# A change to a kernel

A Trainium2 kernel in Tile. Each change is traced through the code before it is run; then its result is given, and at the end why.

## The inputs

From the reference program:

~~~python
D_MODEL = 2048
BATCH = 1
SEQ = 256
DEPTH = 2
HEAD_DIM = 64
RWKV_HEADS = 16
NSA_HEADS = 16
D_RWKV = RWKV_HEADS * HEAD_DIM
D_NSA = NSA_HEADS * HEAD_DIM
D_MIX = D_RWKV + D_NSA
DECAY_LORA = 96
AAA_LORA = 96
MV_LORA = 64
GATE_LORA = 256
GN_EPS = 64e-5
NSA_KV_HEADS = 4
NSA_KV = NSA_KV_HEADS * HEAD_DIM
CMP_BLOCK = 32
CMP_STRIDE = 16
CMP_HIDDEN = 256
SEL_BLOCK = 64
N_SELECT = 8
WINDOW = 512
Q_BLOCK = 128
ROPE_THETA = 10000.0
NEG = -1e30
FORCE = 1e4
D_FF = 4 * D_MODEL
LN_EPS = 1e-5
DN_ALPHA = (2 * DEPTH) ** 0.25
DN_BETA = (8 * DEPTH) ** -0.25
RWKV_COLS = 3 * D_RWKV + DECAY_LORA + AAA_LORA + GATE_LORA
NSA_COLS = D_NSA + 6 * NSA_KV + 3 * NSA_HEADS
IN_COLS = RWKV_COLS + NSA_COLS
kernel_name = "hymba_rwkv7_nsa_deepnorm_adaln"
_drawn_inputs = setup_inputs
def setup_inputs(seed: int = 0) -> dict:
    key = jax.random.key(seed)
    keys = iter(jax.random.split(key, 40))
    nrm = lambda shape, s: jax.random.normal(next(keys), shape, jnp.float32) * s
    unif = lambda shape, lo, hi: jax.random.uniform(next(keys), shape, jnp.float32, lo, hi)
    L, D = DEPTH, D_MODEL
    return {
        "x": nrm((BATCH, SEQ, D), 1.0),
        "c": nrm((BATCH, D), 1.0),
        "w_ada": nrm((L, D, 6 * D), 0.2 * D ** -0.5),
        "b_ada": nrm((L, 6 * D), 0.02),
        "w_in": nrm((L, D, IN_COLS), D ** -0.5),
        "rwkv_mu": unif((L, RWKV_COLS), 0.0, 1.0),
        "rwkv_w0": unif((L, D_RWKV), -6.5, -1.5),
        "rwkv_w2": nrm((L, DECAY_LORA, D_RWKV), 0.5 * DECAY_LORA ** -0.5),
        "rwkv_a0": nrm((L, D_RWKV), 0.1),
        "rwkv_a2": nrm((L, AAA_LORA, D_RWKV), 0.5 * AAA_LORA ** -0.5),
        "rwkv_g2": nrm((L, GATE_LORA, D_RWKV), GATE_LORA ** -0.5),
        "rwkv_k_k": 0.85 + nrm((L, D_RWKV), 0.05),
        "rwkv_k_a": 1.0 + nrm((L, D_RWKV), 0.05),
        "rwkv_r_k": nrm((L, RWKV_HEADS, HEAD_DIM), 0.1),
        "rwkv_lnx_g": 1.0 + nrm((L, D_RWKV), 0.05),
        "rwkv_lnx_b": nrm((L, D_RWKV), 0.02),
        "rwkv_v0": nrm((L - 1, D_RWKV), 0.1),
        "rwkv_v1": nrm((L - 1, D_RWKV, MV_LORA), D_RWKV ** -0.5),
        "rwkv_v2": nrm((L - 1, MV_LORA, D_RWKV), 0.5 * MV_LORA ** -0.5),
        "nsa_cmp_pos": nrm((L, 2, CMP_BLOCK, HEAD_DIM), 0.1),
        "nsa_cmp_w1": nrm((L, 2, CMP_BLOCK * HEAD_DIM, CMP_HIDDEN), (CMP_BLOCK * HEAD_DIM) ** -0.5),
        "nsa_cmp_w2": nrm((L, 2, CMP_HIDDEN, HEAD_DIM), CMP_HIDDEN ** -0.5),
        "w_out": nrm((L, D_MIX, D), DN_BETA * D_MIX ** -0.5),
        "ln1_g": 1.0 + nrm((L, D), 0.05),
        "ln1_b": nrm((L, D), 0.02),
        "mlp_w1": nrm((L, D, D_FF), D ** -0.5),
        "mlp_w2": nrm((L, D_FF, D), DN_BETA * D_FF ** -0.5),
        "ln2_g": 1.0 + nrm((L, D), 0.05),
        "ln2_b": nrm((L, D), 0.02),
    }
def setup_inputs(seed=0):
    import zlib
    import numpy as np
    out = dict(_drawn_inputs(seed))
    spreads = {}
    factors = {'rwkv_w2': 8.0,
     'rwkv_a0': 6.341,
     'rwkv_k_k': 6.233,
     'rwkv_k_a': 5.112,
     'rwkv_lnx_g': 5.844,
     'rwkv_lnx_b': 8.0,
     'rwkv_v0': 8.0,
     'nsa_cmp_pos': 5.565}
    for name, (base, spread) in spreads.items():
        noise = np.random.default_rng([zlib.crc32(name.encode()), seed]).standard_normal(out[name].shape)
        drawn = base * np.exp(spread * noise) if base else spread * noise
        out[name] = __import__('jax').numpy.asarray(drawn.astype(out[name].dtype))
    for name, factor in factors.items():
        out[name] = (out[name] * factor).astype(out[name].dtype)
    return out
~~~

## The kernel

This version passes the check below. Parts that the changes do not touch are left out, as marked.

~~~python
import math
from contextlib import ExitStack, nullcontext
import numpy as np
import concourse.bacc as bacc
import concourse.bass as bass
import concourse.tile as tile
from concourse import mybir
from concourse.bass_utils import run_bass_kernel_spmd
FT = mybir.dt.float32
FR = mybir.dt.float32r
I32 = mybir.dt.int32
AF = mybir.ActivationFunctionType
OP = mybir.AluOpType
PSUM = bass.MemoryType.PSUM
D, T, NL, FF = 2048, 256, 2, 8192
ALPHA = float((2 * NL) ** 0.25)
LN_EPS, GN_EPS = 1e-5, 64e-5
NEG = -1e30
NC_CMP = 15
NS = 20
G1 = 7
LAM = -0.5 * math.exp(-0.5)
KORD = [0, 1, 2, 3, 8, 9, 10, 11, 12, 13, 14, 15, 4, 5, 6, 7]
PAIRS = [(4 * (2 * (j // 4)) + j % 4, 4 * (2 * (j // 4) + 1) + j % 4) for j in range(8)]
VOFF, _o = {}, 0
for _n, _w in (("bada", 96), ("mu", 28), ("w0", 8), ("a0", 8), ("kk", 8), ("ka", 8), ("rk", 8), ("lg", 8), ("lb", 8),
               ("v0", 8), ("l1g", 16), ("l1b", 16), ("l2g", 16), ("l2b", 16)):
    VOFF[_n] = (_o, _w)
    _o += _w
NV = _o
# ... lines 31 to 36 left out
NCST = _o
def constants():
    f = np.float32
    c = np.zeros((128, NCST), f)
    def put(n, v):
        o, w = COFF[n]
        c[:, o:o + w] = v
# ... lines 44 to 57 left out
    put("cos", np.tile(np.cos(ang).T, (4, 1)))
    put("sin", np.tile(np.sin(ang).T, (4, 1)))
# ... lines 60 to 72 left out
    put("o2048", f(1.0 / 2048))
    return c
def lay_out(a):
    f = np.float32
# ... lines 77 to 85 left out
    RW, NB = 3520, 3520 + 1024
# ... lines 87 to 90 left out
    order += list(range(2048, 3072))
    rk = lambda p: list(range(p * 128, p * 128 + 128)) + list(range(1024 + p * 128, 1024 + p * 128 + 128))
    order += [i for p in range(4) for i in rk(p)]
    for i in (0, 1, 2, 4):
        order += list(range(NB + i * 256, NB + i * 256 + 256))
    order += [i for p in range(4, 8) for i in rk(p)]
    order += list(range(NB + 768, NB + 1024)) + list(range(NB + 1280, NB + 1536))
    for j in range(8):
        for h in PAIRS[j]:
            order += list(range(RW + h * 64, RW + h * 64 + 64))
    order = np.array(order)
    assert len(order) == 6144
    w = np.concatenate([a["w_in"], np.zeros((NL, D, 1), f)], 2)[:, :, order]
    def normal(w):
        l, k, n = w.shape
        return w.reshape(l, k // 1024, 8, 128, n // 128, 128).transpose(0, 4, 1, 3, 2, 5).reshape(l, -1, 128, 1024)
    def kout(w, g):
        l, k, n = w.shape
        return w.reshape(l, k // (128 * g), g, 128, n).transpose(0, 1, 3, 2, 4).reshape(l, -1, 128, g * n)
    w0 = w[:1, :, :NS * 128].reshape(1, 8, 2, 128, NS // 4, 2, 256).transpose(0, 1, 4, 3, 5, 2, 6).reshape(1, -1, 128, 1024)
    win = [np.concatenate([w0, normal(w[:1, :, NS * 128:4608])], 1),
# ... lines 112 to 115 left out
    w = a["w_out"][:, np.array(rows)].reshape(NL, 16, 128, D)[:, KORD].reshape(NL, D, D)
    out["wout"] = np.concatenate([np.concatenate([normal(w[:1, :, :1024]), kout(w[1:, :, :1024], 1)], 0), normal(w[..., 1024:])], 1)
    w = a["mlp_w1"]
    out["w1"] = np.concatenate([kout(w[..., :1024], 1), normal(w[..., 1024:])], 1)
    w = a["mlp_w2"]
    out["w2"] = np.concatenate([normal(w[:, g * 2048:(g + 1) * 2048]) for g in range(4)], 1)
    ch = lambda v: v.reshape(NL, -1, 128).transpose(0, 2, 1)
    vec = np.zeros((NL, 128, NV), f)
    def put(n, v, l=slice(None)):
        o, wd = VOFF[n]
        vec[l, :, o:o + wd] = v
    put("bada", ch(a["b_ada"]))
    rcols = np.concatenate([order[:2560], order[3584:4608]])
    mu = np.concatenate([a["rwkv_mu"], np.zeros((NL, 6128 - 3520 + 1), f)], 1)[:, rcols]
    put("mu", ch(mu))
    for n, s in (("w0", "w0"), ("a0", "a0"), ("kk", "k_k"), ("ka", "k_a"), ("rk", "r_k"), ("lg", "lnx_g"), ("lb", "lnx_b")):
        put(n, ch(a["rwkv_" + s].reshape(NL, -1)))
    put("v0", a["rwkv_v0"].reshape(8, 128).T, 1)
    for n, s in (("l1g", "ln1_g"), ("l1b", "ln1_b"), ("l2g", "ln2_g"), ("l2b", "ln2_b")):
        put(n, ch(a[s]))
    out["vec"] = vec
    out["cst"] = constants()
    wa2 = np.stack([a["rwkv_w2"].reshape(NL, 96, 8, 128), a["rwkv_a2"].reshape(NL, 96, 8, 128)], 3)
    out["wa2"] = np.ascontiguousarray(wa2.transpose(0, 2, 1, 3, 4)).reshape(NL, 8, 96, 256)
    out["g2"] = np.ascontiguousarray(a["rwkv_g2"].reshape(NL, 2, 128, 8, 128).transpose(0, 3, 2, 1, 4)).reshape(NL, 8, 128, 256)
    out["v1"] = np.ascontiguousarray(a["rwkv_v1"].reshape(8, 128, 64).transpose(1, 0, 2)).reshape(128, 512)
    out["v2"] = np.ascontiguousarray(a["rwkv_v2"].reshape(64, 1024))
    out["cw1"] = np.ascontiguousarray(a["nsa_cmp_w1"].reshape(NL, 2, 4, 4, 128, 256).transpose(0, 1, 2, 4, 3, 5)).reshape(NL, 2, 4, 128, 1024)
    out["cw2"] = np.ascontiguousarray(a["nsa_cmp_w2"].reshape(NL, 2, 2, 128, 64).transpose(0, 3, 1, 2, 4)).reshape(NL, 128, 256)
    pos = a["nsa_cmp_pos"].reshape(NL, 2, 16, 2, 64).transpose(0, 4, 1, 3, 2).reshape(NL, 64, 64)
    out["pos"] = np.concatenate([pos, pos], 1)
    return {k: np.ascontiguousarray(v, dtype=f) for k, v in out.items()}
def tile_trunk(tc, ap, outT, dbg=None):
    nc = tc.nc
    V, A, G, PE, SY = nc.vector, nc.scalar, nc.gpsimd, nc.tensor, nc.sync
    with ExitStack() as ctx:
        sb = ctx.enter_context(tc.tile_pool(name="sb", bufs=1))
        psp = ctx.enter_context(tc.tile_pool(name="psp", bufs=1, space=PSUM))
        drp = ctx.enter_context(tc.tile_pool(name="drp", bufs=1, space=bass.MemoryType.DRAM))
        BUFS = {"S": 52, "OG": 4, "wf": 5, "wh": 4, "wl": 4, "UR": 8, "TM": 8, "BK": 8, "SV": 2, "QB": 2, "ZV": 2, "Us": 2, "rk": 4, "sh": 2,
                "loa": 1, "loc": 1, "sm": 1, "pc": 2, "tya": 6, "tyc": 6, "tyn": 8,}
        def st(tag, shape, dt=FT, name=None):
            if dbg is not None:
                dbg.setdefault("_sz", {})
                dbg["_sz"][tag] = max(dbg["_sz"].get(tag, 0), int(np.prod(shape[1:])) * 4 * BUFS.get(tag, 1))
            return sb.tile(shape, dt, name=name or tag, tag=tag, bufs=BUFS.get(tag, 1))
        def slab(dt=FT, name="slab"):
            return st("S", [128, T], dt, name)
        def mx(th, shape, name="mx"):
            return psp.tile(shape, FT, name=name, tag="mx" + th, bufs=1 if th in "mn" else 2)
        def accb(shape, name="acc", tag="acc"):
            return psp.tile(shape, FT, name=name, tag=tag, bufs=2)
        def tiny(th, n, dt=FT):
            return st("ty" + th, [128, n], dt)
        cst = st("cst", [128, NCST])
        SY.dma_start(cst, ap["cst"])
        cs = lambda n: cst[:, COFF[n][0]:COFF[n][0] + COFF[n][1]]
        ident = cs("ident")
        Dt = st("Dt", [128, 32, 32])
        G.memset(Dt, 0.0)
        ax_d = drp.tile([128, 16, T], FT, name="ax_d")
        v_d = [drp.tile([128, 8, T], FT, name=f"v_d{l}") for l in range(NL)]
        def mm(o, l, r, start=True, stop=True):
            return PE.matmul(o, l, r, start=start, stop=stop, skip_group_check=True)
        def dump(name, t):
            if dbg and name in dbg:
                SY.dma_start(dbg[name], t)
        def split(hi_src, lo_src=None):
            hi, lo = slab(FR, "hi"), slab(FR, "lo")
            A.copy(hi, hi_src)
            V.tensor_sub(lo, lo_src if lo_src is not None else hi_src, hi.bitcast(FT))
            return hi, lo
        def unit(src):
            wf = st("wf", [128, 1024])
            SY.dma_start(wf, src)
            out = []
            for i in range(2):
                wh, wl = st("wh", [128, 512], FR), st("wl", [128, 512], FR)
                s = slice(i * 512, i * 512 + 512)
                with tc.high_priority(1000000):
                    A.copy(wh, wf[:, s])
                    V.tensor_sub(wl, wf[:, s], wh.bitcast(FT))
                out.append((wh, wl))
            def part(o, n=128):
                s = slice(o % 512, o % 512 + n)
                return out[o // 512][0][:, s], out[o // 512][1][:, s]
            return part
        def mm3(o, w, x, first, last):
            (wh, wl), (xh, xl) = w, x
            mm(o, wh, xh, first, False)
            mm(o, wl, xh, False, False)
            mm(o, wh, xl, False, last)
        fill, done, count = [None], [0], [0]
        def block(src, u0, xs, evict, rot=False, prio=500000):
            bank = accb([128, 2, T])
            acc = bank[:, 0]
            for u in range(2):
                w = unit(src[u0 + u])
                for k in range(8):
                    mm3(acc, w(k * 128), xs[u * 8 + k], u + k == 0, u * 8 + k == 15)
                if fill[0]:
                    fill[0](1)
                count[0] += 1
            with tc.high_priority(prio):
                evict(acc, bank[:, 1]) if rot else evict(acc)
        def kouter(src, u0, xs, evict):
            accs = [accb([128, 2, T], tag=t) for t in ("acc", "acc", "mxc", "mxc")]
            for kt in range(16):
                w = unit(src[u0 + kt])
                for b in range(8):
                    mm3(accs[b // 2][:, b % 2], w(b * 128), xs[kt], kt == 0 and b % 2 == 0, kt == 15)
            with tc.high_priority(500000):
                for b in range(8):
                    evict(b, accs[b // 2][:, b % 2])
        def start(src, hs, ahead, sums):
            lead = (x for g in range(1, 8) for x in ahead(g))
            n, steps, off = 0, 0, 1
            for g in range(8):
                for j, s in enumerate(sums):
                    if j % 2 == 0:
                        w = unit(src[g * len(sums) // 2 + j // 2])
                    bank = accb([128, 2, T], tag=("acc", "mxc", "mxa")[j % 3])
                    for k in range(2):
                        for i in range(2):
                            mm3(bank[:, i], w(j % 2 * 512 + k * 256 + i * 128), hs[2 * g + k], k + i == 0, k == 1)
                            n += 1
                            while steps < off + n // len(sums):
                                next(lead, None)
                                steps += 1
# ... lines 245 to 247 left out
                        else:
                            V.tensor_add(s, s, bank)
        def rsqrt(y, v, t):
            V.tensor_scalar(y.bitcast(I32), v.bitcast(I32), -0.5, 1597463007.0, op0=OP.mult, op1=OP.add)
            for _ in range(3):
                V.tensor_mul(t, y, y)
                V.scalar_tensor_tensor(t, t, -0.5, v, op0=OP.mult, op1=OP.mult)
                V.scalar_tensor_tensor(y, t, 1.5, y, op0=OP.add, op1=OP.mult)
        def head_rsqrt(th, sq, ind, floor):
            tp = mx(th, [128, 2, 2], "tp")
            for i in range(2):
                mm(tp[:, i], sq[:, i * 128:i * 128 + 128], ind)
            v, y, t = tiny(th, 4), tiny(th, 4), tiny(th, 4)
            V.tensor_scalar(v, tp.rearrange("p a b -> p (a b)"), floor, None, op0=OP.max)
            rsqrt(y, v, t)
            ex = st("ex" + th, [128, 4, 64])
            V.tensor_copy(ex, y[:, :, None].to_broadcast([128, 4, 64]))
            b = mx(th, [128, T], "rb")
            for i in range(2):
                PE.transpose(b[:, i * 128:i * 128 + 128], ex[:, 2 * i:2 * i + 2].rearrange("p a b -> p (a b)"), ident)
            return b
        vecs, mods, modh = [], [], st("modh", [128, 96])
        for l in range(NL):
            v = st(f"vec{l}", [128, NV])
            SY.dma_start(v, ap["vec"][l])
            vecs.append(v)
            mods.append((st(f"mod{l}", [128, 96]), modh))
        def vc(l, n, i=None, w=1):
            o, wd = VOFF[n]
            return vecs[l][:, o:o + wd] if i is None else vecs[l][:, o + i:o + i + w]
        def cond_half(h, after):
            cb, th = st("SV", [128, 1024], name="cond"), st("QB", [128, 1024], name="condt")
            src = ap["c"]
            SY.dma_start(cb, bass.AP(tensor=src.tensor, offset=src.offset + h * 1024, ap=[[0, 128], [1, 1024]]))
            A.activation(th, cb, AF.Tanh, scale=0.5)
            with tc.issue_after(after):
                V.scalar_tensor_tensor(cb, th, 1.0, cb, op0=OP.add, op1=OP.mult)
            return cb
        gate = [None]
        def ada(l, b, h, cb):
            wa = st("QB", [128, 1024], name="wa")
            SY.dma_start(wa, ap["wada"][l, b, :, h * 1024:h * 1024 + 1024])
            mod, half = mods[l]
            init = vc(l, "bada", b) if h == 0 else half[:, b:b + 1]
            dst = (half if h == 0 else mod)[:, b:b + 1]
            with tc.issue_after(gate[0]) if gate[0] else nullcontext():
                V.tensor_tensor_reduce(wa, wa, cb, 0.5, init, OP.mult, OP.add, dst)
        MODG = {n: i * 16 for i, n in enumerate(("sh_m", "sc_m", "gt_m", "sh_f", "sc_f", "gt_f"))}
        def md(l, n, i=0, w=16):
            return mods[l][0][:, MODG[n] + i:MODG[n] + i + w]
        cT, cTt = st("cT", [128, 16]), tiny("n", 16)
        SY.dma_start(cT, ap["cT"])
        A.activation(cTt, cT, AF.Tanh, scale=0.5)
        V.scalar_tensor_tensor(cT, cTt, 1.0, cT, op0=OP.add, op1=OP.mult)
        V.tensor_scalar(cT, cT, 0.5, None, op0=OP.mult)
        one_sc = st("osc0", [128, 16])
        hs = []
        def ada_pe(src, u0, dst, bank, tag, n, gs):
            gv = bank([128, 512], "gv")
            for q in range(4):
                ws = []
                for u in range(4 * q // n, 4 * (q + 1) // n):
                    w = st(tag, [128, n, 512], name="wap")
                    part = src[u0 + u * n // 2].rearrange("p (a b) -> p a b", a=2)
                    SY.dma_start(w, part if n == 2 else part[:, u % 2:u % 2 + 1])
                    ws += [w[:, k] for k in range(n)]
                def part_mm(c):
                    kt = 4 * q + c
                    return mm(gv[c * 32:c * 32 + 32], cT[:, kt:kt + 1].to_broadcast([128, 32]), ws[c], q == 0, q == 3).ins
                with tc.issue_after(part_mm(3)), tc.high_priority(3000000):
                    for c in range(3):
                        part_mm(c)
                yield
            w = 512 // len(gs)
            for i, g in enumerate(gs):
                gs[i] = st(g, [128, w], name="gs")
                A.copy(gs[i], gv[:, i * w:i * w + w])
            gt = gv.rearrange("p (a b) -> p a b", a=4)
            for i in range(4):
                PE.transpose(gt[:, i], gs[i * 128 // w][:, i * 128 % w:i * 128 % w + 128], ident)
            V.tensor_reduce(dst, gt[:, :, 0:128:32], axis=mybir.AxisListType.X, op=OP.add)
        def first(g):
            m4 = tiny("n", 4)
            yield from ada_pe(ap["wad0"], 8 * g, m4, lambda *a: mx("nm"[g % 2], *a), "UR", 1, ["QN"])
            xs = []
            for kt in (2 * g, 2 * g + 1):
                xs.append(st("BK", [128, T], name="xin"))
                SY.dma_start(xs[-1], ap["xT"][:, kt])
            with tc.high_priority(2000000):
                operands(g, m4, xs)
        def operands(g, m4, xs):
            ks = slice(2 * g, 2 * g + 2)
            V.tensor_add(md(0, "sh_m")[:, ks], m4[:, 0:2], vc(0, "bada", MODG["sh_m"] + 2 * g, 2))
            V.tensor_add(md(0, "sc_m")[:, ks], m4[:, 2:4], vc(0, "bada", MODG["sc_m"] + 2 * g, 2))
            V.tensor_scalar(one_sc[:, ks], md(0, "sc_m")[:, ks], 1.0, None, op0=OP.add)
            for kt, x in zip((2 * g, 2 * g + 1), xs):
                hi, lo, h = slab(FR, "hhi"), slab(FR, "hlo"), st("sh", [128, T + 1], name="h")
                A.activation(hi, x, AF.Identity, bias=md(0, "sh_m", kt, 1), scale=one_sc[:, kt:kt + 1])
                V.tensor_scalar(h[:, :T], x, one_sc[:, kt:kt + 1], md(0, "sh_m", kt, 1), op0=OP.mult, op1=OP.add)
                V.tensor_sub(lo, h[:, :T], hi.bitcast(FT))
                hs.append((hi, lo))
        for l in range(NL):
            dv = st(f"dv", [128, 28 + 8 * 5], name="dv")
# ... lines 351 to 356 left out
            def shifted(acc, b, dst):
                t = st("sh", [128, T + 1], name="sht")
                G.memset(t[:, 0:1], 0.0)
                A.mul(t[:, 1:T + 1], acc, vc(l, "mu", b))
                V.scalar_tensor_tensor(dst, acc, omu[:, b:b + 1], t[:, 0:T], op0=OP.mult, op1=OP.add)
            lora, vT, rkt = {}, [None] * 8, {}
            def ev0(b, acc):
                t = st(f"lx{b}", [128, T]) if b < 4 else slab(name="vT") if b < 12 else st("rk", [128, T])
                shifted(acc, b, t)
                if b < 4:
                    lora[b] = t
                elif b < 12:
                    vT[b - 4] = t
                else:
                    rkt[b - 12] = t
            if l == 0:
                with tc.manual_schedule(engines={PE.engine}):
                    for _ in first(0):
                        pass
                    sums = [st("TM", [128, 2, T], name="sum") for _ in range(6)]
                    pair = st("SV", [128, 2, 2, T], name="sum")
                    sums += [pair[:, 0], pair[:, 1]] + [st("TM", [128, 2, T], name="sum") for _ in range(2)]
                    start(win, hs, first, sums)
                for b in range(16):
# ... lines 381 to 396 left out
            if l > 0:
                v1 = st("QB", [128, 8, 64], name="v1")
                v2 = st("QB", [64, 1024], name="v2")
                SY.dma_start(v2, ap["v2"])
                SY.dma_start(v1, ap["v1"].rearrange("p (a b) -> p a b", a=8))
# ... lines 402 to 406 left out
                for p in range(8):
                    vf = st("BK", [128, T], name="vf")
                    SY.dma_start(vf, v_d[0][:, p])
                    z = mx("nm"[p % 2], [128, T], "pv2")
# ... lines 411 to 420 left out
            def rwkv_a(pi, p, r, k, H):
                vt = slab(name="vt")
                SY.dma_start(vt, v_d[l][:, pi])
                wa = st("loa", [96, 256], name="wa2")
                SY.dma_start(wa, ap["wa2"][l, pi])
                zw, za = mx("a", [128, T], "zw"), mx("a", [128, T], "za")
                mm(zw, wa[:, 0:128], lora[0][0:96])
                mm(za, wa[:, 128:256], lora[1][0:96])
                th, cum, P = st("a1", [128, T]), st("a2", [128, T]), st("a3", [128, 4, 65])
                Pi = th
# ... lines 431 to 454 left out
                A.copy(bk[64:128, :, 2], bk[64:128, :, 0])
                V.scalar_tensor_tensor(sq, r, vc(l, "rk", pi), kp, op0=OP.mult, op1=OP.mult)
                halves = [(slice(h * 64, h * 64 + 64), slice(64 - h * 64, 128 - h * 64)) for h in range(2)]
                mts = [mx("a", [128, 4, 128], "mt") for h in range(2)]
                for h, (me, ot) in enumerate(halves):
                    ur, tm = st("UR", [128, 4, 128]), st("TM", [128, 4, 128])
                    H["UR"][p][h], H["TM"][p][h] = ur, tm
                    G.memset(tm, 0.0)
                    V.tensor_mul(ur[me, :, 0:64], c4(kkn)[me], P[me, :, 0:64])
                    V.tensor_mul(ur[me, :, 64:128], c4(r)[me], P[me, :, 1:65])
                for c in range(4):
                    for h, (me, ot) in enumerate(halves):
                        mm(mts[h][:, c], bk[me, c, h:h + 2].rearrange("p a b -> p (a b)"), H["UR"][p][h][me, c])
                for h, (me, ot) in enumerate(halves):
                    ur, tm, mt = H["UR"][p][h], H["TM"][p][h], mts[h]
                    rm = cs("rmask")
                    V.tensor_mul(ur[ot], mt[ot], rm[ot, None, :].to_broadcast([64, 4, 128]))
# ... lines 472 to 478 left out
                    for c in range(4):
                        PE.transpose(tp[:, c], bk[me, c, h:h + 2].rearrange("p a b -> p (a b)"), ident[me, me])
                    bt = st("BK", [128, 4, 64])
                    H["BK"][p][h] = bt
                    A.copy(bt, tp)
                vp = mx("a", [64, 4, 2, 64], "vp")
                for c in range(4):
                    mm(vp[:, c].rearrange("p a b -> p (a b)"), vt[:, c * 64:c * 64 + 64], cs("cent"))
                A.copy(H["SV"][0][64:128, p], vp[:, :, 0])
                A.copy(H["SV"][1][0:64, p], vp[:, :, 1])
                bp = mx("a", [128, T], "bonus")
                mm(bp, cs("bones"), sq)
                V.tensor_mul(vt, bp, vt)
                H["bv"][p] = vt
            def rwkv_b(H):
                Mu, Tt = st("QB", [128, 32, 32], name="Mu"), st("QB", [128, 32, 32], name="Tt")
                V.transpose(Mu.rearrange("p a b -> p (a b)"), Dt.rearrange("p a b -> p (a b)"))
                G.memset(Tt, 0.0)
                G.memset(Tt.rearrange("p a b -> p (a b)")[:, 0:1024:33], 1.0)
                tmp = st("Sc", [128, 256], name="fs")
                for j in range(31):
# ... lines 500 to 503 left out
                    V.tensor_sub(Tt[:, j + 1:32, 0:w], Tt[:, j + 1:32, 0:w], x)
                O1 = st("QB", [128, 32, 32], name="O1")
                V.transpose(O1.rearrange("p u t -> p t u"), Tt)
                for h in range(2):
                    for q in range(2):
                        r0 = h * 64 + q * 32
                        for p in range(4):
                            (A.copy if q == 0 else V.tensor_copy)(H["TM"][p][h][r0:r0 + 32, :, q * 32:q * 32 + 32],
                                                                 O1[r0:r0 + 32, p * 4:p * 4 + 4])
                O2 = st("QB", [128, 32, 32], name="O2")
                V.transpose(O2.rearrange("p u c -> p c u"), Tt.rearrange("p i c -> p c i"))
                for h in range(2):
                    q0, q1 = h * 64, h * 64 + 32
                    hp = mx("c", [128, 4, 4, 32], "hp")
                    for p in range(4):
                        for c in range(4):
                            mm(hp[q1:q1 + 32, p, c], H["TM"][p][h][q0:q0 + 32, c, 32:64], O2[q0:q0 + 32, p * 4 + c])
                    hsb = st("QB", [128, 4, 4, 32], name="hsb")
                    A.copy(hsb[q1:q1 + 32], hp[q1:q1 + 32])
                    xp = mx("c", [128, 4, 4, 32], "xp")
                    for p in range(4):
                        for c in range(4):
                            mm(xp[q0:q0 + 32, p, c], hsb[q1:q1 + 32, p, c], H["TM"][p][h][q1:q1 + 32, c, 32:64])
                    for p in range(4):
                        A.mul(H["TM"][p][h][q0:q0 + 32, :, 32:64], xp[q0:q0 + 32, p], -1.0)
            def rwkv_c(H):
                SV = H["SV"]
                og = H["og"] = [st("OG", [128, T], name="og") for _ in range(4)]
                Sc = st("Sc", [128, 4, 64])
                G.memset(Sc, 0.0)
                for h in range(2):
                    G.memset(SV[h][h * 64:h * 64 + 64, :, 0], 0.0)
                for c in range(4):
                    up = mx("c", [128, 4, 64], "up")
                    for p in range(4):
                        for h in range(2):
                            mm(up[h * 64:h * 64 + 64, p], H["UR"][p][h][:, c, 0:64], SV[h][:, p, c])
                    us = st("Us", [128, 4, 64])
                    A.copy(us, up)
                    zp = mx("c", [128, 4, 64], "zp")
                    for p in range(4):
                        for h in range(2):
                            mm(zp[h * 64:h * 64 + 64, p], H["TM"][p][h][:, c, 0:64], us[:, p])
                    ZV = [st(f"ZV", [128, 4, 64]) for _ in range(2)]
                    for h in range(2):
                        me, ot = slice(h * 64, h * 64 + 64), slice(64 - h * 64, 128 - h * 64)
                        G.tensor_copy(ZV[h][ot], SV[h][ot, :, c])
                        if h == 0:
                            A.mul(ZV[h][me], zp[me], -1.0)
                        else:
                            V.tensor_scalar(ZV[h][me], zp[me], -1.0, None, op0=OP.mult)
                    if c < 3:
                        sp = mx("c", [128, 4, 64], "sp")
                        for p in range(4):
                            for h in range(2):
                                mm(sp[h * 64:h * 64 + 64, p], H["BK"][p][h][:, c], ZV[h][:, p])
                        t = st("Us", [128, 4, 64], name="snew")
                        V.tensor_add(t, sp, Sc)
# ... lines 562 to 601 left out
            def half_in(half):
                H = {"UR": [[None] * 2 for _ in range(4)], "TM": [[None] * 2 for _ in range(4)], "BK": [[None] * 2 for _ in range(4)],
# ... lines 604 to 615 left out
            def half_out(half, H):
                rwkv_b(H)
                rwkv_c(H)
                rwkv_out(H, half)
            def mid_ada(g):
                m4 = st("m4", [128, 4])
                if g < G1:
                    yield from ada_pe(ap["wad1"], 8 * g, m4, lambda *a: mx("m", *a), "wf", 2, ["S", "S"])
                else:
                    yield from ada_pe(ap["wad1"], 8 * g, m4, lambda *a: mx("c", *a), "UR", 1, ["QN"])
                o = 32 + 4 * g
                V.tensor_add(mods[0][0][:, o:o + 4], m4, vc(0, "bada", o, 4))
            ada_gen = (x for g in range(12 if l == 0 else 0) for x in mid_ada(g))
            def extra(n):
                for _ in range(n):
                    next(ada_gen, None)
                    done[0] += 1
            def spread(n):
                want[0] += 4 * G1 / (72 - 2 * NS)
                while done[0] < min(int(want[0]), 4 * G1):
                    extra(1)
# ... lines 637 to 639 left out
            def rope(acc, rp, dst):
                x = st("n1", [128, T], name="rx")
                A.copy(x, acc)
                mm(rp, cs("rot"), x, False, True)
                V.tensor_mul(x, x, cs("cos"))
                s = st("n2", [128, T], name="rsn")
                V.tensor_mul(s, rp, cs("sin"))
                V.tensor_add(dst, x, s)
# ... lines 648 to 662 left out
            def compress_in(kv):
                kcp = st("QN", [128, 16, 4, 16], name="kcp")
                G.memset(kcp[:, :, :, NC_CMP:16], 0.0)
                for g in range(4):
                    rows = slice((g % 2) * 64, (g % 2) * 64 + 64)
                    for jj in range(2):
                        src = cin[kv][g // 2]
                        s = bass.AP(tensor=src.tensor, offset=src[rows, jj:jj + 1].offset, ap=[[src.ap[0][0], 64], [2, 16], [16, NC_CMP]])
                        V.tensor_add(kcp[jj * 64:jj * 64 + 64, :, g, 0:NC_CMP], s, pos[rows, kv, jj, :, None].to_broadcast([64, 16, NC_CMP]))
                return kcp
            def compress(kv, kcp):
                hid = mx("n", [128, 256], "hid")
                for q in range(4):
                    w = st("wf", [128, 4, 256], name="cw1")
                    SY.dma_start(w, ap["cw1"][l, kv, q].rearrange("p (a b) -> p a b", a=4))
                    for j in range(4):
# ... lines 679 to 724 left out
            for q in range(8):
                w = unit(win[u + q])
                for k in range(2):
                    xh, xl = hs[2 * q + k]
                    wh, wl = w(k * 512, 512)
                    for i in range(2):
                        c = slice(i * 128, i * 128 + 128)
                        mm(va[i], xh[:, c], wh, q + k == 0, False)
                        mm(va[i], xl[:, c], wh, False, False)
                        mm(va[i], xh[:, c], wl, False, q + k == 8)
            u += 8
            Vt = []
            for i in range(2):
                Vt.append([slab(name="Vt") for _ in range(2)])
                for a in range(2):
                    A.copy(Vt[i][a], va[i][:, a * T:a * T + T])
            last_ins, last_max = [None], [None]
            def attend(j, q):
# ... lines 743 to 767 left out
                o = mx("n", [128, T], "ot")
                mm(o, vcb[:, gp], cts, True, False)
                am = cs("amask")
                rows = [slice(h * 64, h * 64 + 64) for h in range(2)]
                for br in range(2):
# ... lines 773 to 775 left out
                    if last_max[0]:
                        tc.add_manual_dep(ins, last_max[0].name, mybir.DependencyInfo(mybir.DependencyClass.Sync, mybir.DependencyReason.DATA), reason="pair")
# ... lines 778 to 781 left out
                    P = st("a9" if br else "sm", [128, 2, 384], name="P")
# ... lines 783 to 795 left out
                    for i in range(2):
# ... lines 797 to 802 left out
                        last_ins[0] = (A.copy if i == 0 else V.tensor_copy)(pts, pt).ins
                        out = lambda h: mm(o[rows[h], 128 * i:T], Vt[i][br][:, gp * 128 + h * 64:gp * 128 + h * 64 + 64], pts[:, h], False, i == 1)
                        with tc.issue_after(out(0).ins), tc.high_priority(3000000):
                            out(1)
                mix[8 + j] = q
                A.copy(q, o)
            for j in range(8):
                q = st("rk" if j < 4 else "S", [128, T], name="q")
                block(win, u, hs, lambda acc, rp: rope(acc, rp, q), True)
                u += 2
# ... lines 813 to 815 left out
            mix = [split(mix[j]) for j in KORD]
            cc = [cond_half(h, last_ins[0]) for h in range(2)]
            assert u == 96
            if dbg:
# ... lines 820 to 823 left out
            def norm_start():
                return {"t": [], "s0": None, "sd": None, "sq": None}
            def add_sq(N, d):
                if N["sq"] is None:
                    N["sq"] = st("a3", [128, T], name="sq")
                    A.activation(N["sq"], d, AF.Square)
                else:
                    x = st("a7", [128, T], name="d2")
                    A.activation(x, d, AF.Square)
                    V.tensor_add(N["sq"], N["sq"], x)
            def norm_add(N, t):
                m = len(N["t"])
                N["t"].append(t)
                if m == 1:
                    N["s0"] = st("a1", [128, T], name="s0")
                    V.tensor_add(N["s0"], N["t"][0], t)
                elif 1 < m < 8:
                    V.tensor_add(N["s0"], N["s0"], t)
                if m == 7:
                    mp = mx("n", [128, T], "m0p")
                    mm(mp, cs("o1024").to_broadcast([128, 128]), N["s0"])
                    N["m0"] = st("a2", [128, T], name="m0")
                    A.copy(N["m0"], mp)
                    for x in N["t"]:
                        V.tensor_sub(x, x, N["m0"])
                        add_sq(N, x)
                elif m >= 8:
                    V.tensor_sub(t, t, N["m0"])
                    if m == 8:
                        N["sd"] = st("a5", [128, T], name="sd")
                        V.tensor_copy(N["sd"], t)
                    elif m < 15:
                        V.tensor_add(N["sd"], N["sd"], t)
                    if m < 15:
                        add_sq(N, t)
                if m == 14:
                    tp = N["tp"] = mx("n", [128, 2, 2], "ltp")
                    for a, x in enumerate((N["sd"], N["sq"])):
                        for i in range(2):
                            mm(tp[:, a, i:i + 1], x[:, i * 128:i * 128 + 128], cs("o2048"), a + i == 0, False)
            def keep_warm(ins, n):
                idle = mx("c", [128, T], "idle")
                with tc.issue_after(ins):
                    for _ in range(n):
                        mm(idle, ident, cst[:, 0:T])
            def norm_end(N, emit, last=False):
                with tc.high_priority(3000000):
                    tp = N["tp"]
                    sq = st("a7", [128, T], name="d2")
                    A.activation(sq, N["t"][15], AF.Square)
                    for a, x in enumerate((N["t"][15], sq)):
                        for i in range(2):
                            ins = mm(tp[:, a, i:i + 1], x[:, i * 128:i * 128 + 128], cs("o2048"), False, a + i == 2).ins
                    if not last:
                        keep_warm(ins, 4)
                    dm, v, t, ab = (tiny("n", n) for n in (2, 2, 2, 4))
                    A.activation(t, tp[:, 0], AF.Square)
                    V.tensor_copy(dm, tp[:, 0])
                    V.scalar_tensor_tensor(v, tp[:, 1], LN_EPS, t, op0=OP.add, op1=OP.subtract)
                    rsqrt(ab[:, 0:2], v, t)
                    V.tensor_mul(ab[:, 2:4], ab[:, 0:2], dm)
                    AB = mx("m", [128, 2, 2, 128], "AB")
                    for a in range(2):
                        for i in range(2):
                            ins = PE.transpose(AB[:, a, i], ab[:, 2 * a + i:2 * a + i + 1].to_broadcast([128, 128]), ident).ins
                    if not last:
                        keep_warm(ins, 3)
                fl = lambda x: x.rearrange("p a b -> p (a b)")
                A_, B_ = fl(AB[:, 0]), fl(AB[:, 1])
                if last:
                    cp = st("SV", [128, 2, T], name="ABs")
                    A.copy(cp.rearrange("p a b -> p (a b)"), AB.rearrange("p a i b -> p (a i b)"))
                with tc.manual_schedule(engines={A.engine}) if last else nullcontext():
                    for m in range(16):
                        d = N["t"][m]
                        if last and m % 3 == 2:
                            G.tensor_mul(d, d, cp[:, 0])
                            G.tensor_sub(d, d, cp[:, 1])
                        else:
                            V.tensor_mul(d, d, A_)
                            V.tensor_sub(d, d, B_)
                        emit(m, d)
            def affine(n, g, b, sc, sh):
                dvv = st("dv", [128, 4, 16], name=n)
                o = tiny("n", 16)
                V.tensor_scalar(o, sc, 1.0, None, op0=OP.add)
                V.tensor_mul(dvv[:, 0], g, o)
                V.tensor_mul(dvv[:, 1], b, o)
                V.tensor_add(dvv[:, 1], dvv[:, 1], sh)
                V.tensor_scalar(dvv[:, 2], g, ALPHA, None, op0=OP.mult)
                V.tensor_scalar(dvv[:, 3], b, ALPHA, None, op0=OP.mult)
                return dvv
            def modulated(m, xn, dv4, hs):
                hi, lo, h = slab(FR, "hhi"), slab(FR, "hlo"), st("sh", [128, T + 1], name="h")
                A.activation(hi, xn, AF.Identity, bias=dv4[:, 1, m:m + 1], scale=dv4[:, 0, m:m + 1])
                V.tensor_scalar(h[:, :T], xn, dv4[:, 0, m:m + 1], dv4[:, 1, m:m + 1], op0=OP.mult, op1=OP.add)
                hs.append((hi, lo))
                return V.tensor_sub(lo, h[:, :T], hi.bitcast(FT))
            ada_todo = [(0, b) for b in range(80, 96)] + [(1, b) for b in range(76)] if l == 0 else [(1, b) for b in range(76, 96)]
            quota = [0.0, len(ada_todo) / 121 if l == 0 else 0.2]
            def some_ada(n):
                quota[0] += n * quota[1]
                while quota[0] >= 1:
                    quota[0] -= 1
                    if ada_todo:
                        al, b = ada_todo.pop(0)
                        for h in range(2):
                            ada(al, b, h, cc[h])
            og1 = st("og1", [128, 16])
            V.tensor_scalar(og1, md(l, "gt_m"), 1.0, None, op0=OP.add)
            N = norm_start()
            res = [st("UR", [128, 2, T], name="res") for _ in range(8)]
            def ev_out(m, acc):
                x = st("BK", [128, T], name="axr")
                if l == 0:
                    SY.dma_start(x, ap["xT"][:, m])
                    A.mul(x, x, ALPHA)
                else:
                    SY.dma_start(x, ax_d[:, m])
                t = res[m // 2][:, m % 2]
                V.scalar_tensor_tensor(t, acc, og1[:, m:m + 1], x, op0=OP.mult, op1=OP.add)
                norm_add(N, t)
            if l > 0:
                some_ada(20)
            dv4 = affine("aff1", vc(l, "l1g"), vc(l, "l1b"), md(l, "sc_f"), md(l, "sh_f"))
            wout = ap["wout"][l]
            if l > 0:
                kouter(wout, 0, mix, ev_out)
            for m in range(8 if l > 0 else 0, 16):
                block(wout, 2 * m, mix, lambda acc: ev_out(m, acc), prio=3000000 if m == 15 else 500000)
                if l == 0 and m < 6:
                    some_ada(1)
            hs = []
            def emit1(m, xn):
                gate[0] = modulated(m, xn, dv4, hs).ins
                A.activation(xn, xn, AF.Identity, bias=dv4[:, 3, m:m + 1], scale=dv4[:, 2, m:m + 1])
            norm_end(N, emit1)
            if dbg and f"h{l}" in dbg:
                for m in range(16):
                    SY.dma_start(dbg[f"h{l}"][:, m], hs[m][0].bitcast(FT))
            y = [st("TM", [128, 2, T], name="y") for _ in range(8)]
            og2 = st("og2", [128, 16])
            N = norm_start()
            w1, w2 = ap["w1"][l], ap["w2"][l]
            for g in range(4):
                if g == 3 and l == 0:
                    dv4 = affine("aff2", vc(l, "l2g"), vc(l, "l2b"), md(1, "sc_m"), md(1, "sh_m"))
                hid = [None] * 16
                def ev_hid(b, acc):
                    hi, lo = (st("BK" if b < 4 else "OG" if b < 6 else "rk" if b < 8 else "S", [128, T], FR, n) for n in ("hi", "lo"))
                    t = st(("n1", "n2", "a6", "c6")[b % 4], [128, T], name="relu2")
                    A.activation(t, acc, AF.Relu)
                    A.activation(hi, t, AF.Square)
                    A.activation(t, t, AF.Square)
                    gate[0] = V.tensor_sub(lo, t, hi.bitcast(FT)).ins
                    hid[b] = (hi, lo)
                for b in range(16):
                    if g == 0 and b < 8:
                        if b == 0:
                            kouter(w1, 0, hs, ev_hid)
                        continue
                    block(w1, 2 * (g * 16 + b), hs, lambda acc: ev_hid(b, acc))
                    some_ada(1)
                for m in range(16):
                    yt = y[m // 2][:, m % 2]
                    def ev_y(acc):
                        if g == 0:
                            A.copy(yt, acc)
                        elif g < 3:
                            gate[0] = V.tensor_add(yt, yt, acc).ins
                        else:
                            gate[0] = V.tensor_add(yt, yt, acc).ins
                            if m == 0:
                                V.tensor_scalar(og2, md(l, "gt_f"), 1.0, None, op0=OP.add)
                            t = res[m // 2][:, m % 2]
                            V.scalar_tensor_tensor(t, yt, og2[:, m:m + 1], t, op0=OP.mult, op1=OP.add)
                            norm_add(N, t)
                    block(w2, g * 32 + 2 * m, hid, ev_y, prio=3000000 if g * 16 + m == 63 else 500000)
                    some_ada(1)
            some_ada(1000)
            if l == 0:
                hs = []
                def emit2(m, xn):
                    modulated(m, xn, dv4, hs)
                    A.activation(xn, xn, AF.Identity, bias=dv4[:, 3, m:m + 1], scale=dv4[:, 2, m:m + 1])
                    SY.dma_start(ax_d[:, m], xn)
                norm_end(N, emit2)
            else:
                def emit3(m, xn):
                    A.activation(xn, xn, AF.Identity, bias=vc(l, "l2b", m), scale=vc(l, "l2g", m))
                    SY.dma_start(outT[:, m], xn)
                norm_end(N, emit3, True)
def kernel(**inputs):
    arrays = lay_out(inputs)
    nc = bacc.Bacc("TRN2", target_bir_lowering=False, num_devices=1)
    aps = {n: nc.dram_tensor("in_" + n, a.shape, FT, kind="ExternalInput").ap() for n, a in arrays.items()}
    outT = nc.dram_tensor("outT", (128, 16, T), FT, kind="ExternalOutput").ap()
    with tile.TileContext(nc) as tc:
        tile_trunk(tc, aps, outT)
    r = run_bass_kernel_spmd(nc, [{"in_" + n: a for n, a in arrays.items()}], core_ids=[0])
    o = np.asarray(r.results[0]["outT"])
    return np.ascontiguousarray(o.transpose(1, 0, 2).reshape(D, T).T)[None]
~~~

## The check

Each version is built for the chip and then run in the instruction-level simulator with its race detector on. The run must end, and the outputs must be finite and agree with the reference within bounds. A version can fail by a data race, a semaphore race, a deadlock, NaN or inf, wrong values, a read of memory that it has not written, or a refusal by the build. The simulator fills memory that was never written with NaN and refuses most reads of bytes that still belong to an earlier tile. Tile gives a tile its slot at its first write; tiles of one tag take their slots in the order in which the code first writes them, while other ready work may be reordered; a deadlock over slots is found when the kernel is built. The race detector takes semaphore waits and drains, with what follows from them, as order. Queue order serves between TensorE's matmuls and transposes, except in the row-tile case below; on another engine it does not order a compute instruction's write after an earlier compute instruction's read, whatever the distance. It also counts as data races, when nothing orders them, two engines on one PSUM bank and 32-partition quadrant, reads included; two matmuls from different row tiles of one tiling mode into one bank and quadrant; and two Pool instructions in which different Q7 cores both read or both write the same 16 partitions, the cores being counted from each operand's start partition. A wait on an engine's compute instruction covers its earlier compute instructions. Most reads of SBUF or PSUM bytes last written under another tensor's name are refused, padding included.

## Change 1, to the kernel above

~~~diff
--- before.py
+++ after.py
@@ -152,7 +152,7 @@
         sb = ctx.enter_context(tc.tile_pool(name="sb", bufs=1))
         psp = ctx.enter_context(tc.tile_pool(name="psp", bufs=1, space=PSUM))
         drp = ctx.enter_context(tc.tile_pool(name="drp", bufs=1, space=bass.MemoryType.DRAM))
-        BUFS = {"S": 52, "OG": 4, "wf": 5, "wh": 4, "wl": 4, "UR": 8, "TM": 8, "BK": 8, "SV": 2, "QB": 2, "ZV": 2, "Us": 2, "rk": 4, "sh": 2,
+        BUFS = {"S": 52, "OG": 4, "wf": 5, "wh": 4, "wl": 4, "UR": 8, "TM": 8, "BK": 8, "SV": 2, "QB": 5, "ZV": 2, "Us": 2, "rk": 4, "sh": 2,
                 "loa": 1, "loc": 1, "sm": 1, "pc": 2, "tya": 6, "tyc": 6, "tyn": 8,}
         def st(tag, shape, dt=FT, name=None):
             if dbg is not None:
@@ -284,9 +284,11 @@
                 V.scalar_tensor_tensor(cb, th, 1.0, cb, op0=OP.add, op1=OP.mult)
             return cb
         gate = [None]
-        def ada(l, b, h, cb):
+        def ada_load(l, b, h):
             wa = st("QB", [128, 1024], name="wa")
             SY.dma_start(wa, ap["wada"][l, b, :, h * 1024:h * 1024 + 1024])
+            return l, b, h, wa
+        def ada_sum(l, b, h, wa, cb):
             mod, half = mods[l]
             init = vc(l, "bada", b) if h == 0 else half[:, b:b + 1]
             dst = (half if h == 0 else mod)[:, b:b + 1]
@@ -920,15 +922,18 @@
                 hs.append((hi, lo))
                 return V.tensor_sub(lo, h[:, :T], hi.bitcast(FT))
             ada_todo = [(0, b) for b in range(80, 96)] + [(1, b) for b in range(76)] if l == 0 else [(1, b) for b in range(76, 96)]
-            quota = [0.0, len(ada_todo) / 121 if l == 0 else 0.2]
-            def some_ada(n):
+            ada_todo = [(al, b, h) for al, b in ada_todo for h in range(2)]
+            quota = [0.0, len(ada_todo) / 118 if l == 0 else 0.4]
+            landed = []
+            def some_ada(n, lag=3):
                 quota[0] += n * quota[1]
-                while quota[0] >= 1:
+                while quota[0] >= 1 and (ada_todo or len(landed) > lag):
                     quota[0] -= 1
                     if ada_todo:
-                        al, b = ada_todo.pop(0)
-                        for h in range(2):
-                            ada(al, b, h, cc[h])
+                        landed.append(ada_load(*ada_todo.pop(0)))
+                    if len(landed) > lag:
+                        w = landed.pop(0)
+                        ada_sum(*w, cc[w[2]])
             og1 = st("og1", [128, 16])
             V.tensor_scalar(og1, md(l, "gt_m"), 1.0, None, op0=OP.add)
             N = norm_start()
@@ -1000,7 +1005,7 @@
                             norm_add(N, t)
                     block(w2, g * 32 + 2 * m, hid, ev_y, prio=3000000 if g * 16 + m == 63 else 500000)
                     some_ada(1)
-            some_ada(1000)
+            some_ada(1000, 0)
             if l == 0:
                 hs = []
                 def emit2(m, xn):
@@ -1015,7 +1020,7 @@
                 norm_end(N, emit3, True)
 def kernel(**inputs):
     arrays = lay_out(inputs)
-    nc = bacc.Bacc("TRN2", target_bir_lowering=False, num_devices=1)
+    nc = bacc.Bacc("TRN2", target_bir_lowering=False, num_devices=1, dynamic_dma_scratch_size=1024)
     aps = {n: nc.dram_tensor("in_" + n, a.shape, FT, kind="ExternalInput").ap() for n, a in arrays.items()}
     outT = nc.dram_tensor("outT", (128, 16, T), FT, kind="ExternalOutput").ap()
     with tile.TileContext(nc) as tc:
~~~

### Trace

1. The diff, hunk by hunk.
- `BUFS`: tag `"QB"` goes from 2 to 5 slots.
- `ada` splits into `ada_load` (tile `wa` and its `SY.dma_start`) and `ada_sum` (the `tensor_tensor_reduce` into `half` or `mod`).
- `ada_todo` becomes a list of `(al, b, h)` halves. The rates become `len/118` and 0.4, and a list `landed` with `lag=3` sits between load and sum.
- The tail call becomes `some_ada(1000, 0)`.
- `bacc.Bacc` gets `dynamic_dma_scratch_size=1024`.

2. Space. The widest printed `QB` tile is `[128, 1024]` fp32, 4096 bytes per partition, so three more slots add 12288 bytes. The Trainium skill puts the DMA-descriptor scratch at 16 KiB per partition and says it holds the SWDGE descriptor rings. If 1024 counts bytes per partition, 15360 bytes come free, which covers the growth with 3072 to spare. The full total cannot be formed from the printed lines.

3. Does any DMA need the shrunken scratch? Every printed DMA is `SY.dma_start`, which is the hardware descriptor path. The printed `G` calls are `memset`, `tensor_copy`, `tensor_mul` and `tensor_sub`, none of them a DMA. The smaller ring is not used by any printed line.

4. Slots of `QB`: can a load starve a needed tile? A trip of the loop loads first, so `landed` reaches at most 4 tiles, and then the oldest is summed. Five slots hold them. Between the first `some_ada` of a layer and its `some_ada(1000, 0)`, no other printed code takes `QB`: `condt` is allocated in `cond_half` earlier, and `v1`, `v2`, `Mu`, `Tt`, `O1`, `O2` and `hsb` come before it in the layer or in the next layer. In `rwkv_b` the order of allocations is unchanged and only has more room. The sums take tiles in load order through `landed.pop(0)`. No slot cycle appears here.

5. Operands of `ada_sum`. `w = landed.pop(0)` is `(l, b, h, wa)`, and `ada_sum(*w, cc[w[2]])` binds `cb` to `cc[h]`. The body still reads `wa`, `cb`, `init`, `dst`. For h = 0 it writes `half[:, b]`; for h = 1 it reads that column and writes `mod[:, b]`. Halves of one b are adjacent in the list, so h = 0 always precedes h = 1. The operands are the same as before, and legal.

6. Layer 0 by hand. 16 + 76 = 92 columns make 184 halves, and the rate is 184/118 = 1.559. Calls: six in the `wout` loop (m < 6), eight for g = 0 with b from 8 to 15, 48 for the other groups, and 64 after `w2` blocks, making 126.
- First trip: quota 1.559, one load, no sum.
- Second: quota 2.118, two loads, `landed` at 3.
- Third: quota 1.678, a fourth load, then the first sum.

By the start of g = 3 there are 6 + 24 + 32 + 32 = 94 calls, about 146 loads and 143 sums. `aff2` reads `md(1, "sc_m")` and `md(1, "sh_m")`, columns 0 to 31 of `mod1`. These are list items 16 to 47, so 96 sums are needed, and 143 cover them. `og2` in layer 0 needs `gt_f`, columns 80 to 95, which are the first 32 halves. That is covered also.

7. End of layer 0. `some_ada(1000, 0)` runs until `ada_todo` is empty and `len(landed) > 0` is false. Everything left is summed, and the loop condition ends it. At that point `mod1` has columns 0 to 75 written. Layer 1 makes a new `ada_todo` for b = 76 to 95, 40 halves, with an empty `landed`.

8. Layer 1 start. Who writes `sc_f` before `aff1`? The lines are `if l > 0: some_ada(20)`, then `dv4 = affine("aff1", ..., md(l, "sc_f"), md(l, "sh_f"))`. By `MODG`, `sh_f` starts at 48 and `sc_f` at 64, so `aff1` reads columns 48 to 79 of `mod1`. Columns 76 to 79 have to come from this call.

Before the change, 20 × 0.2 = 4 columns were done whole, exactly 76 to 79. Now the quota is 20 × 0.4 = 8.0, so eight trips:
- Trip 1 loads (76, 0), trip 2 (76, 1), trip 3 (77, 0); `landed` is 3, no sum.
- Trip 4 loads (77, 1) and sums (76, 0).
- Trip 5 loads (78, 0) and sums (76, 1), so column 76 of `mod1` is written.
- Trip 6 loads (78, 1) and sums (77, 0).
- Trip 7 loads (79, 0) and sums (77, 1), writing column 77.
- Trip 8 loads (79, 1) and sums (78, 0), which goes into `half` only.

Left in `landed` are (78, 1), (79, 0) and (79, 1). The default `lag=3` holds them back, and the next `some_ada` call is in the `w1` loop, after `aff1` and `norm_end`.

9. Could columns 78 and 79 of `mod1` hold something from another writer? `operands` and `mid_ada` write `md(0, ...)` and `mods[0][0]`. The only printed writer of `mods[1][0]` is `ada_sum` with l = 1, and in layer 0 it stops at b = 75. The tile has its own tag `mod1`, allocated once, and no `memset` of it is printed. The two columns are unwritten at this point.

10. Can Tile move the later sums ahead of the read? The sums of (78, 1) and (79, 1) are traced after `affine`, so a write that follows the read is kept behind it. Reordering cannot rescue the order of the code. The missing data is therefore certain on every schedule.

11. What follows the read. `affine` does `V.tensor_scalar(o, sc, 1.0, ...)` on all 16 columns, with `sc[:, 14:16]` never written and NaN-filled. `dvv[:, 0]` and `dvv[:, 1]` are then NaN at m = 14 and 15, `modulated` feeds them to `hs[14]` and `hs[15]`, and both reach every `w1` block. If the read itself were let through, the output would be NaN.

12. The remaining places. In layer 1 the other `gt_f` columns 80 to 95 are needed only at g = 3. About 88 calls × 0.4 = 35 further trips have run by then, and only 32 more loads plus 3 held sums are owed, so these are reached. Fetching `wa` earlier adds no access without a tracked dependency.

13. Weighing. Space, slots and layer 0 close by their counts. The certain fault is in layer 1: `aff1` reads columns 78 and 79 of `mod1` before any instruction writes them, because the lag holds three of the eight halves. The forecast is a read of never-written memory, with NaN as its alternative appearance.

Verdict before the run: it reads memory that it has not written, or goes out of bounds (chance of passing: 3 in 100).

### Result

The version read memory that it had not written, or went out of bounds.

~~~text
RuntimeError: Attempt to read data for sbuf tensor mod1_76 (id: 12) accessed memory that's partially uninitialized
~~~

## Trying a fix

Step 8 found it: `mod1_76` is tile `mod1`, and `aff1` reads columns 78 and 79 before their held sums. Step 12 missed the same slip: with `ada_todo` empty, three sums stay held past `og2`, leaving columns 94 and 95 unwritten. Both places need draining.

~~~diff
--- before.py
+++ after.py
@@ -928,9 +928,9 @@
             def some_ada(n, lag=3):
                 quota[0] += n * quota[1]
-                while quota[0] >= 1 and (ada_todo or len(landed) > lag):
+                while quota[0] >= 1 and (ada_todo or landed):
                     quota[0] -= 1
                     if ada_todo:
                         landed.append(ada_load(*ada_todo.pop(0)))
-                    if len(landed) > lag:
+                    if len(landed) > (lag if ada_todo else 0):
                         w = landed.pop(0)
                         ada_sum(*w, cc[w[2]])
@@ -950,5 +950,5 @@
                 norm_add(N, t)
             if l > 0:
-                some_ada(20)
+                some_ada(20, 0)
             dv4 = affine("aff1", vc(l, "l1g"), vc(l, "l1b"), md(l, "sc_f"), md(l, "sh_f"))
             wout = ap["wout"][l]
~~~

With lag 0, the eight trips before `aff1` sum eight halves, columns 76 to 79. The other 32 halves need 35 trips; 104 calls precede `og2`, giving about 41, and an empty `ada_todo` now lets the last three drain. At most four tiles wait in five slots, and no tile is added. The remaining risk is the smaller DMA scratch or a space total resting on left-out lines, though the first run got past the build. Chance of passing: 90 in 100.

The patched version passed the check.

The pass confirms that the three lines together are enough; no run tested the drain before `og2` alone, so that half rests on the count, and the patched version was not run on a chip. The patch cures the fault. It gives up the lag for the first eight halves of layer 1 and, once `ada_todo` is empty, for the last three; the split, the five slots and the smaller scratch stay.

## Why change 1 failed

What decides is whether the last sum of each column stands before its reader in the code, since Tile keeps a later write behind an earlier read. Before the change, 20 × 0.2 = 4 finished four whole columns, 76 to 79, ahead of `aff1`, and no sum was ever held back.

The second fault has its own rule: a loop that holds items back has to release them before their reader, also once nothing is left to load. `len(landed) > lag` did not, so (94, 1), (95, 0) and (95, 1) waited for `some_ada(1000, 0)`, behind the `og2` that reads `gt_f`.

A chip is harmed too: by the code both reads precede their writes, so leftover bytes would scale two channel chunks (not run).

The trace in hindsight. Step 8 decided it, and its count of eight loads and five sums holds. Step 9 found no other printed writer, and step 10 that reordering cannot help.

Step 12 is false: "32 more loads plus 3 held sums are owed, so these are reached". After the last load the condition `len(landed) > lag` is 3 > 3, so the loop stops and the last three sums stay held, whatever quota remains. Its 88 calls are those before g = 3; 104 precede the `og2` read itself, and neither count releases the three sums.

The result settles that the build accepted the space in step 2 and found no slot deadlock in step 4; step 2 rested on a guess at the unit of 1024.

To carry over. When one-step work is split into load and delayed sum, count the sums, not the loads, finished before each reader, and check that the loop drains the held items once the list is empty and before the last reader.
